# A change to a kernel

A Trainium2 kernel in Tile. Each change is traced through the code before it is run; then its result is given, and at the end why.

## The inputs

From the reference program:

~~~python
D_MODEL = 1024
BATCH = 1
SEQ = 2048
DEPTH = 1
CTX_LEN = 256
GRID_W = 64
EPS = 1e-6
NEG_INF = -1e30
GDN_HEADS = 4
GDN_DK = 128
GDN_DV = 128
GDN_QKV = GDN_HEADS * (2 * GDN_DK + GDN_DV)
GDN_WIDTH = GDN_HEADS * GDN_DV
SHORT_CONV = 5
CHUNK = 64
ATT_HEADS = 8
ATT_KV_HEADS = 2
ATT_GROUP = ATT_HEADS // ATT_KV_HEADS
ATT_HD = 64
ATT_WIDTH = ATT_HEADS * ATT_HD
ATT_KV_WIDTH = ATT_KV_HEADS * ATT_HD
WINDOW = 128
ATT_BLOCK = 128
ROPE_BASE = 10000.0
AXIS_DIM = ATT_HD // 2
STATE_SIZES = (GDN_QKV, 2 * GDN_HEADS, 2 * GDN_HEADS, ATT_KV_WIDTH, ATT_KV_WIDTH)
REST_SIZES = (GDN_WIDTH, ATT_WIDTH, ATT_WIDTH, D_MODEL, D_MODEL)
N_STATE = GDN_QKV + 4 * GDN_HEADS + 2 * ATT_KV_WIDTH
N_IN = N_STATE + GDN_WIDTH + 2 * ATT_WIDTH + 2 * D_MODEL
kernel_name = 'hybrid_gdn_swa_prefix_dit'
_drawn_inputs = setup_inputs
def setup_inputs(seed: int = 0) -> dict:
    key = jax.random.key(seed)
    ks = jax.random.split(key, 18)
    f32 = jnp.float32
    def nrm(k, shape, s):
        return jax.random.normal(k, shape, f32) * s
    x = nrm(ks[0], (BATCH, SEQ, D_MODEL), 1.0)
    c = nrm(ks[1], (BATCH, D_MODEL), 1.0)
    ctx = nrm(ks[2], (BATCH, CTX_LEN, D_MODEL), 1.0)
    c_ctx = nrm(ks[3], (D_MODEL,), 1.0)
    norm_w = 1.0 + nrm(ks[4], (DEPTH, D_MODEL), 0.02)
    w_mod = nrm(ks[5], (DEPTH, D_MODEL, 3 * D_MODEL), 0.5 * D_MODEL ** -0.5)
    b_mod = nrm(ks[6], (DEPTH, 3 * D_MODEL), 0.01)
    w_in = nrm(ks[7], (DEPTH, D_MODEL, N_IN), D_MODEL ** -0.5)
    conv_w = nrm(ks[8], (DEPTH, SHORT_CONV, GDN_QKV), SHORT_CONV ** -0.5)
    a_log = jnp.log(jax.random.uniform(ks[9], (DEPTH, 2, GDN_HEADS), f32, 1.0, 16.0))
    dt = jnp.exp(jax.random.uniform(ks[10], (DEPTH, 2, GDN_HEADS), f32, math.log(1e-3), math.log(1e-1)))
    dt_bias = dt + jnp.log(-jnp.expm1(-dt))
    gdn_norm_w = 1.0 + nrm(ks[11], (DEPTH, GDN_DV), 0.02)
    q_norm_w = 1.0 + nrm(ks[12], (DEPTH, ATT_HD), 0.02)
    k_norm_w = 1.0 + nrm(ks[13], (DEPTH, ATT_HD), 0.02)
    sink = nrm(ks[14], (DEPTH, ATT_HEADS), 0.5)
    w_proj_a = nrm(ks[15], (DEPTH, GDN_WIDTH, D_MODEL), GDN_WIDTH ** -0.5)
    w_proj_b = nrm(ks[16], (DEPTH, ATT_WIDTH, D_MODEL), ATT_WIDTH ** -0.5)
    w_out = nrm(ks[17], (DEPTH, D_MODEL, D_MODEL), D_MODEL ** -0.5)
    return {'x': x, 'c': c, 'ctx': ctx, 'c_ctx': c_ctx, 'norm_w': norm_w, 'w_mod': w_mod,
            'b_mod': b_mod, 'w_in': w_in, 'conv_w': conv_w, 'a_log': a_log, 'dt_bias': dt_bias,
            'gdn_norm_w': gdn_norm_w, 'q_norm_w': q_norm_w, 'k_norm_w': k_norm_w, 'sink': sink,
            'w_proj_a': w_proj_a, 'w_proj_b': w_proj_b, 'w_out': w_out}
def setup_inputs(seed=0):
    import zlib
    import numpy as np
    out = dict(_drawn_inputs(seed))
    spreads = {}
    factors = {'ctx': 7.737,
     'c_ctx': 3.769,
     'norm_w': 8.0,
     'b_mod': 8.0,
     'a_log': 3.843,
     'gdn_norm_w': 8.0,
     'q_norm_w': 8.0,
     'k_norm_w': 8.0,
     'sink': 8.0}
    for name, (base, spread) in spreads.items():
        noise = np.random.default_rng([zlib.crc32(name.encode()), seed]).standard_normal(out[name].shape)
        drawn = base * np.exp(spread * noise) if base else spread * noise
        out[name] = jnp.asarray(drawn.astype(out[name].dtype))
    for name, factor in factors.items():
        out[name] = (out[name] * factor).astype(out[name].dtype)
    return out
~~~

## The kernel

This version passes the check below. Parts that the changes do not touch are left out, as marked.

~~~python
from contextlib import ExitStack, nullcontext
import numpy as np
import concourse.bass as bass
import concourse.tile as tile
from concourse import mybir
F32 = mybir.dt.float32
F32R = mybir.dt.float32r
BF16 = mybir.dt.bfloat16
AF = mybir.ActivationFunctionType
ALU = mybir.AluOpType
AX = mybir.AxisListType
PSUM = bass.MemoryType.PSUM
DRAM = bass.MemoryType.DRAM
L, LC, D = 2048, 256, 1024
KT = D // 128
NB, NCB = L // 128, LC // 128
NC = NB + NCB
H = 4
EPS = 1e-6
C_ST, C_QB = 1536, 2320
C_ZA, C_ZB, C_GA, C_GB = 1808, 2832, 3344, 4368
NST = 272
VB, SB, KB = 1, 1, 1
def f32(ap):
    return ap.bitcast(F32)
def hybrid(tc, ins, out, dbg=None, upto=9):
    nc = tc.nc
    V, S, G, T = nc.vector, nc.scalar, nc.gpsimd, nc.tensor
    ctx = ExitStack()
    with ctx:
        _hybrid(ctx, tc, nc, V, S, G, T, ins, out, dbg, upto)
def _hybrid(ctx, tc, nc, V, S, G, T, ins, out, dbg, upto):
    dma = nc.sync.dma_start
    adma = nc.scalar.dma_start
    dram = ctx.enter_context(tc.tile_pool(name="dram", bufs=1, space=DRAM))
    cst = ctx.enter_context(tc.tile_pool(name="cst", bufs=1))
    pers = ctx.enter_context(tc.tile_pool(name="pers", bufs=1))
    def dscr(name, shape, dt=F32):
        return dram.tile(shape, dt, name=name)
    def mem(tag):
        if dbg is not None:
            print("MEM", tag, tile.free_sbuf_bytes_per_partition(tc))
    def dump(name, t):
        if dbg is not None and name in dbg:
            dma(dbg[name], t)
    ident = cst.tile([128, 128], F32, name="ident")
    dma(ident, ins["k_mats"][0])
    identr = cst.tile([128, 128], F32R, name="identr")
    V.tensor_copy(identr, ident)
    w_in = ins["w_in"][0]
    expo = cst.tile([128, 2], F32, name="expo")
    V.memset(expo[:, 0:1], -0.5)
    V.memset(expo[:, 1:2], 0.5)
    def rsq(o, x, j=0):
        G.tensor_tensor(o, x, expo[:, j:j + 1].to_broadcast(list(x.shape)), op=ALU.pow)
    modA = pers.tile([128, KT, 2], F32, name="modA")
    modB = pers.tile([128, KT, 2], F32, name="modB")
    silc = pers.tile([128, KT, 2], F32, name="silc")
    bg = pers.tile([128, NC, 16], F32, name="bg")
    al = pers.tile([128, 8], F32, name="al")
    dtb = pers.tile([128, 8], F32, name="dtb")
    rstd = pers.tile([128, NC], F32, name="rstd")
    beta = pers.tile([128, NC, 8], F32, name="beta")
    g = pers.tile([128, NC, 8], F32, name="g")
    ghi = pers.tile([128, NC, 8], F32R, name="ghi")
    glo = pers.tile([128, NC, 8], F32R, name="glo")
    many = lambda nm, n, shape: [dscr(f"{nm}{i}", shape) for i in range(n)]
    Ksp = dscr("Ksp", [2, 2, 128, NC * 128])
    Vsp = dscr("Vsp", [NC, 128, 2, 128])
# ... lines 70 to 92 left out
    def hpool(name, groups):
        p = tc.tile_pool(name=name, bufs=1, side="right", reuse_waits="tile")
        hpools.append(p)
        p_ = p.__enter__()
        for gi in groups:
            n = LC if gi == 4 else 512
            hh[gi] = p_.tile([128, KT, n], F32R, name=f"hh{gi}", tag=f"hh{gi}")
            hl[gi] = p_.tile([128, KT, n], F32R, name=f"hl{gi}", tag=f"hl{gi}")
        return p_
    hh, hl = {}, {}
    hA = hpool("hA", [0, 1])
    hpool("hB", [2])
    pst = {"left": None, "right": None, "n": 0}
    def psum_phase(side, **banks):
        if pst[side]:
            pst[side][0].__exit__(None, None, None)
            pst[side] = None
        if banks:
            pst["n"] += 1
            pool = tc.tile_pool(name=f"ps{pst['n']}", bufs=1, space=PSUM, side=side, reuse_waits="tile")
            pst[side] = (pool, pool.__enter__(), banks)
            for tag, n in banks.items():
                pst[side][1].tile([128, 1024 if tag == "sc" else 512], F32, name=f"{tag}_", tag=tag, bufs=n)
    def psum(tag, shape, dt=F32, name=None):
        _, p, banks = pst["left" if tag in pst["left"][2] else "right"]
        return p.tile(shape, dt, name=name or tag, tag=tag, bufs=banks[tag])
    def acc(shape, dt=F32, name="acc"):
        return psum("acc", shape, dt, name)
    psum_phase("left", acc=3)
    psum_phase("right", hps=4, kt=1)
    def hsrc(c):
        if c < NCB:
            return hh[4][:, :, c * 128:c * 128 + 128], hl[4][:, :, c * 128:c * 128 + 128]
        b = c - NCB
        o = (b % 4) * 128
        return hh[b // 4][:, :, o:o + 128], hl[b // 4][:, :, o:o + 128]
    def scalars1():
# ... lines 130 to 133 left out
        V.tensor_scalar(beta, beta, 1.0, None, op0=ALU.add)
        V.reciprocal(beta, beta)
        buf = py.tile([128, 516], F32, name="spb", tag="y", bufs=4)
# ... lines 137 to 139 left out
        S.activation(e, e, AF.Exp, scale=-1.0)
        V.tensor_scalar(d, e, 2.0, None, op0=ALU.add)
        V.reciprocal(d, d)
        V.tensor_tensor(e, e, d, op=ALU.mult)
        V.tensor_tensor(d, e, e, op=ALU.mult)
        p = py.tile([128, 512], F32, name="spp", tag="cacc")[:, 0:144].rearrange("p (c n) -> p c n", n=8)
# ... lines 146 to 149 left out
        V.tensor_tensor(p, p, e, op=ALU.mult)
        V.tensor_scalar(xx, xx, 0.0, None, op0=ALU.max)
        V.scalar_tensor_tensor(p, p, 2.0, xx, op0=ALU.mult, op1=ALU.add)
        V.tensor_tensor(g, p, al.unsqueeze(1).to_broadcast(sh), op=ALU.mult)
        V.tensor_copy(ghi, g)
        V.tensor_tensor(glo, g, f32(ghi), op=ALU.subtract)
    def decays(pool, matr, c, le, ge):
        dps = psum("gps", [128, H, 128], name="dps")
        n = 0
        for d, m in ((0, le), (1, ge)):
            for gx in (ghi, glo):
                gm = (pool.tile([128, H, 128], F32R, name="gm", bufs=2) if n < 2 else pb.tile([128, H, 128], F32R, name="gm", tag="dtl", bufs=1) if n == 2 else pb.tile([128, H, 128], F32R, name="gm", tag="st"))
# ... lines 162 to 169 left out
        dt = pb.tile([128, H, 128], F32, name="dt", tag="o")
        S.activation(dt, dps, AF.Exp)
        adma(Dsp[c], dt)
    def mod_gate(pool, ones):
        for n in range(2):
            cs_ = slice(2 * D + n * 512, 2 * D + n * 512 + 512)
            gacc = pool.tile([128, 512], F32, name="gacc", bufs=1)
            for k in range(KT):
                wm = pool.tile([128, 512], F32, name="wmg", bufs=2)
# ... lines 179 to 183 left out
            yield
            gsum = psum(f"gd{n}", [1, 512], name=f"gsum{n}")
            T.matmul(gsum, lhsT=ones[:, 0:1], rhs=gacc, start=True, stop=True)
            grow = ev.tile([1, 512], F32, name="grow", tag="rt")
# ... lines 188 to 192 left out
    def weights(src, kt, by_act=False):
        wh = wq.tile([128, KT, 128], F32R, name="wh")
        wl = wq.tile([128, KT, 128], F32R, name="wl")
        for k in range(0, kt, 4):
            wr = wq.tile([128, 4, 128], F32, name="wr", bufs=2)
            dma(wr, src[k * 128:(k + 4) * 128].rearrange("(k p) c -> p k c", p=128))
            if by_act:
                S.copy(wh[:, k:k + 4], wr)
            else:
                G.tensor_scalar(wh[:, k:k + 4], wr, 1.0, 1.0, op0=ALU.mult, op1=ALU.mult)
            V.tensor_tensor(wl[:, k:k + 4], wr, f32(wh[:, k:k + 4]), op=ALU.subtract)
        return wh, wl
    ORDER = [8, 9, 10, 11, 4, 5, 6, 7]
    if True:
        px_ = tc.tile_pool(name="p0x", bufs=4, reuse_waits="tile")
        px = px_.__enter__()
        pm_ = tc.tile_pool(name="p0m", bufs=1, side="right", reuse_waits="tile")
        pm = pm_.__enter__()
        rows = pm.tile([40, 128], F32, name="rows")
        for r, n, src in ((0, 8, ins["c"]), (8, 8, ins["c_ctx"].rearrange("(o n) -> o n", o=1)),
                          (16, 8, ins["norm_w"]), (24, 16, ins["b_mod"][:, 0:2 * D])):
            dma(rows[r:r + n], src.rearrange("o (k p) -> (o k) p", p=128))
        cols = psum("kt", [128, 40], name="cols")
        T.transpose(cols, rows, ident[0:40, 0:40])
        craw = pm.tile([128, 40], F32, name="craw")
        V.tensor_copy(craw, cols)
        cc_ = craw[:, 0:16].rearrange("p (c k) -> p k c", c=2)
        nw, bm = craw[:, 16:24], craw[:, 24:40]
        ct = pm.tile([128, KT, 2], F32, name="ct")
        S.activation(ct, cc_, AF.Tanh, scale=0.5)
        V.scalar_tensor_tensor(ct, ct, 1.0, cc_, op0=ALU.add, op1=ALU.mult)
        V.tensor_scalar(silc, ct, 0.5, None, op0=ALU.mult)
        sil4 = pm.tile([128, KT, 4], F32R, name="sil4")
        V.tensor_copy(sil4[:, :, 0:2], silc)
        V.tensor_tensor(sil4[:, :, 2:4], silc, f32(sil4[:, :, 0:2]), op=ALU.subtract)
        sel = pm.tile([4, 2], F32, name="sel")
        V.tensor_tensor(sel, ident[0:4, 0:2], ident[0:4, 2:4], op=ALU.add)
        def load_x(c):
            xt = px.tile([128, D], F32, name="xt")
            src = ins["ctx"][0, c * 128:(c + 1) * 128] if c < NCB else ins["x"][0, (c - NCB) * 128:(c - NCB + 1) * 128]
            dma(xt, src)
            return xt
        def norm_x(c, xt):
            ss = px.tile([128, 2], F32, name="ss")
            for j in range(2):
                junk = px.tile([128, 512], BF16, name="junk", bufs=1)
# ... lines 239 to 241 left out
                else:
                    junk2 = px.tile([128, 512], BF16, name="junk2", bufs=1)
# ... lines 244 to 250 left out
        modT = pm.tile([128, 16, 2], F32, name="modT")
        for j in range(2):
            mps = [psum("acc" if n == 0 else "hps", [4, 512], name=f"mps{n}") for n in range(2)]
            for k in range(KT):
                wm = pm.tile([128, D], F32, name="wm", bufs=7)
                wm_dma = dma(wm, ins["w_mod"][0, k * 128:(k + 1) * 128, j * D:j * D + D])
                wmh = pm.tile([128, D], F32R, name="wmh", bufs=2)
                wml = pm.tile([128, D], F32R, name="wml", bufs=2)
                S.copy(wmh, wm)
                V.tensor_tensor(wml, wm, f32(wmh), op=ALU.subtract)
                for w in (wmh, wml):
                    for n in range(2):
# ... lines 263 to 268 left out
            mrow = pm.tile([4, D], F32, name="mrow", tag="wm", bufs=7)
            for n in range(2):
                (V.tensor_copy if n % 2 else S.copy)(mrow[:, n * 512:n * 512 + 512], mps[n])
            mtp = psum("kt", [128, 8, 2], name="mtp")
            for i in range(8):
                T.matmul(mtp[:, i], lhsT=mrow[:, i * 128:i * 128 + 128], rhs=sel, start=True, stop=True)
# ... lines 275 to 280 left out
        def make_h(xts, hi, lo, cc):
            n = len(xts) * 128
            for k in range(0, KT, 2):
                h32 = px.tile([128, 2, 256], F32, name="h32", bufs=2)
                for i in range(2):
                    ps = psum("hps", [128, 512])
                    for j, xt in enumerate(xts):
                        T.transpose(ps[:, j * 128:(j + 1) * 128], xt[:, (k + i) * 128:(k + i + 1) * 128], ident)
                    S.activation(h32[:, i, :n], ps[:, :n], AF.Identity, scale=modA[:, k + i, cc:cc + 1],
                                 bias=modB[:, k + i, cc:cc + 1])
                G.tensor_scalar(hi[:, k:k + 2], h32[:, :, :n], 1.0, 1.0, op0=ALU.mult, op1=ALU.mult)
                V.tensor_tensor(lo[:, k:k + 2], h32[:, :, :n], f32(hi[:, k:k + 2]), op=ALU.subtract)
# ... lines 293 to 295 left out
        pa_ = tc.tile_pool(name="p1a", bufs=2, side="right", reuse_waits="tile")
        pa = pa_.__enter__()
        pw_ = tc.tile_pool(name="p1w", bufs=1, side="right", reuse_waits="tile")
        pw = pw_.__enter__()
        make_h(pre, hh[4], hl[4], 1)
        def tm_weights(col, n):
            wh = pw.tile([128, KT, NST], F32R, name="wh", tag="wh")
            wl = pw.tile([128, KT, NST], F32R, name="wl", tag="wl")
            for k in range(KT):
                wr = pw.tile([128, NST], F32, name="wr", tag="wr", bufs=3)
                dma(wr[:, :n], w_in[k * 128:(k + 1) * 128, col:col + n])
                S.copy(wh[:, k, :n], wr[:, :n])
                V.tensor_tensor(wl[:, k, :n], wr[:, :n], f32(wh[:, k, :n]), op=ALU.subtract)
            return wh[:, :, :n], wl[:, :, :n]
        def tm_dense(c, wh, wl, n):
            ps = acc([128, 512], name="tmps")
            xh, xl = hsrc(c)
            for k in range(KT):
                T.matmul(ps[:, :n], lhsT=xh[:, k], rhs=wh[:, k], start=k == 0, stop=False)
                T.matmul(ps[:, :n], lhsT=xl[:, k], rhs=wh[:, k], start=False, stop=False)
                T.matmul(ps[:, :n], lhsT=xh[:, k], rhs=wl[:, k], start=False, stop=k == KT - 1)
            return ps[:, :n]
# ... lines 318 to 322 left out
        def norm_w(pool, nm):
            wn = pool.tile([128, 2, 64], F32, name="wn", bufs=1)
            with tc.issue_after(wm_dma.ins):
                dma(wn[:, 0], ins[nm].to_broadcast([128, 64]))
            x, y = (wn[:, j].rearrange("p (a h f) -> p a h f", a=2, h=2) for j in range(2))
            G.tensor_copy(y[:, :, 0], x[:, :, 1])
            G.tensor_copy(y[:, :, 1], x[:, :, 0])
            return wn
        wn = norm_w(pa, "k_norm_w")
        def qk_norm_rope(pool, bufs, ps, nh, c, wn):
            ps = ps.rearrange("p (h d) -> p h d", d=64)
            sq = pool.tile([128, 4, 64], F32, name="sq", tag="sq", bufs=bufs)
            S.activation(sq[:, :nh], ps, AF.Square)
            ss = pool.tile([128, 4], F32, name="ssn", bufs=bufs)
# ... lines 337 to 339 left out
            xn = pool.tile([128, 4, 64], F32, name="xn", bufs=bufs)[:, :nh]
# ... lines 341 to 345 left out
            cw = pool.tile([128, 2, 64], F32, name="cw", bufs=bufs)
# ... lines 347 to 349 left out
            t2 = pool.tile([128, 4, 64], F32, name="t2", tag="sq", bufs=bufs)[:, :nh]
# ... lines 351 to 358 left out
        def state_pair(c, pss):
            vst = pa.tile([128, 2, 2, 2, 64], F32R, name="vst", bufs=VB)
            sq = pa.tile([128, 4, 64], F32, name="sq", bufs=SB)
# ... lines 362 to 368 left out
            ss = pa.tile([128, 4], F32, name="ssn")
# ... lines 370 to 372 left out
            xn = pa.tile([128, 4, 64], F32, name="xn", bufs=SB)
# ... lines 374 to 379 left out
            else:
                cw = pa.tile([128, 2, 2, 64], F32, name="cw")
# ... lines 382 to 384 left out
                t2 = pa.tile([128, 4, 64], F32, name="t2", tag="sq", bufs=SB)
# ... lines 386 to 394 left out
            kh = pa.tile([128, 4, 2, 2, 64], F32R, name="kh", bufs=KB)
# ... lines 396 to 398 left out
            ks = pa.tile([128, 2, 2, 2, 128], F32, name="ks", bufs=KB)
# ... lines 400 to 407 left out
        def q_block(pool, c, hv, ps, wn):
            y = qk_norm_rope(pool, 2, ps, 4, c, wn)
            qh = pb.tile([128, 4, 2, 64], F32R, name="qh", tag="st")
            S.copy(qh[:, :, 0], y)
            V.tensor_tensor(qh[:, :, 1], y, f32(qh[:, :, 0]), op=ALU.subtract)
            kt = psum("zt", [128, 4, 128], F32R)
            for h in range(4):
                T.transpose(kt[:, h], qh[:, h].rearrange("p x d -> p (x d)"), identr)
            qs = pb.tile([128, 4, 128], F32, name="qs", tag="o")
            S.copy(qs, f32(kt))
            adma(Qsp[c - NCB, :, hv * 4:hv * 4 + 4], qs)
        mem("p1a")
        state_pair(0, [tm_dense(c, wh, wl, NST) for c in range(NCB)])
        for gi in range(8):
# ... lines 422 to 429 left out
            if gi == 7:
                px_.__exit__(None, None, None)
                wq_ = tc.tile_pool(name="wts", bufs=2, reuse_waits="tile")
# ... lines 433 to 439 left out
    pers2_ = tc.tile_pool(name="pers2", bufs=1)
    pers2 = pers2_.__enter__()
    mats = pers2.tile([128, 5, 128], F32, name="mats")
    dma(mats, ins["k_mats"][1:6].rearrange("m p c -> p m c"))
    le, ge, gt, lt, ones = (mats[:, j] for j in range(5))
    br = pers2.tile([128, NC, 8], F32, name="br")
    brs = pers2.tile([128, NC, 8], F32, name="brs")
    npre = pers2.tile([128, NC, 8], F32, name="npre")
    suf = pers2.tile([128, NC, 8], F32, name="suf")
    tot = pers2.tile([128, NC, 8], F32, name="tot")
    ssk = pers2.tile([128, NC, H], F32, name="ssk")
    rk2 = pers2.tile([128, NC, H], F32, name="rk2")
    rin = pers2.tile([128, NC, H], F32, name="rin")
    alpha = pers2.tile([128, NB, H], F32, name="alpha")
    cw = pers2.tile([128, 12, 5], F32, name="cw")
    def fm_dense(ps, w, xh, xl, kt=KT):
        wh, wl = w
        for k in range(kt):
            T.matmul(ps, lhsT=wh[:, k], rhs=xh[:, k], start=k == 0, stop=False)
            T.matmul(ps, lhsT=wh[:, k], rhs=xl[:, k], start=False, stop=False)
            T.matmul(ps, lhsT=wl[:, k], rhs=xh[:, k], start=False, stop=k == kt - 1)
    def scalars2(pool):
# ... lines 462 to 470 left out
        V.tensor_tensor(brs, br, suf, op=ALU.mult)
        for j in range(2):
            ps = psum("zt", [72, 128])
            T.transpose(ps, br[:, j * 9:j * 9 + 9].rearrange("p c d -> p (c d)"), ident)
            bt = pool.tile([72, 128], F32, name="bt", tag="st")
# ... lines 476 to 478 left out
    ev_ = tc.tile_pool(name="ev", bufs=2, reuse_waits="tile")
    ev = ev_.__enter__()
    py_ = tc.tile_pool(name="p1y", bufs=2, reuse_waits="tile")
    py = py_.__enter__()
    pb_ = tc.tile_pool(name="p1b", bufs=2, reuse_waits="tile")
# ... lines 484 to 487 left out
    def conv(y, m, n):
        a = py.tile([128, 512], F32, name="cacc")[:, :n]
        S.activation(a, y[:, 0:n], AF.Copy, scale=cw[:, m, 0:1])
        for t in range(1, 5):
            V.scalar_tensor_tensor(a, y[:, t:t + n], cw[:, m, t:t + 1], a, op0=ALU.mult, op1=ALU.add)
        S.activation(y[:, 0:n], a, AF.Tanh, scale=0.5)
        last_conv[0] = V.scalar_tensor_tensor(a, y[:, 0:n], 1.0, a, op0=ALU.add, op1=ALU.mult)
        return a
    def decay_of(h, c0, nn):
        dt = pb.tile([128, 4, 128], F32, name="dtl", bufs=1)[:, :nn]
        dma(dt, Dsp[c0:c0 + nn, :, h].rearrange("c p i -> p c i"))
        return dt
    def spill_blocks(d, t, c0, nn, h):
        for b in range(2):
            r = slice(b * 64, b * 64 + 64)
            dma(Nsp[d][c0:c0 + nn, h, b].rearrange("c r i -> r c i"), t[r, :, r])
        dma(offsp[d][c0:c0 + nn, :, h].rearrange("c r i -> r c i"), t[64:128, :, 0:64])
    def finish(m, z, c0, n):
# ... lines 506 to 510 left out
        if m < 4:
            dma(qTsp[h, :, b0 * 128:b0 * 128 + n], z)
            kT = pb.tile([128, 4, 128], F32, name="kTl", tag="st")
# ... lines 514 to 519 left out
        if m < 8:
            dt = decay_of(h, c0, nn)
            for j in range(nn):
                junk = pb.tile([128, 128], BF16, name="junk", bufs=1)
# ... lines 524 to 528 left out
            p = pb.tile([128, 4, 128], F32, name="p", tag="o")[:, :nn]
# ... lines 530 to 534 left out
        if m >= 4:
            st = pb.tile([128, 4, 128], F32, name="st")[:, :nn]
            S.copy(st, ps[:, :nn])
            spill((ksp if m < 8 else vsp)[c0:c0 + nn, :, h], st)
        if 4 <= m < 8:
# ... lines 540 to 542 left out
            pt = pb.tile([128, 4, 128], F32, name="pt", tag="o")[:, :nn]
            S.copy(pt, pps[:, :nn])
            spill_blocks(0, pt, c0, nn, h)
    def qkv(order, after, w=None, beside=()):
        w = w or weights(w_in[:, order[0] * 128:order[0] * 128 + 128], KT)
        beside = iter(beside)
        for mi, m in enumerate(order):
# ... lines 550 to 552 left out
            for si, (xh, xl, c0, n) in enumerate(segs):
                ps = acc([128, 512], name="lps")[:, :n]
                fm_dense(ps, w, xh, xl)
                y = py.tile([128, 516], F32, name="y", bufs=4)
# ... lines 557 to 589 left out
    dc_ = tc.tile_pool(name="decay", bufs=1, side="right", reuse_waits="tile")
    dc = dc_.__enter__()
    def all_decays():
        matr = ev.tile([128, 4, 128], F32R, name="matr", tag="rt")[:, 0:2]
        V.tensor_copy(matr, mats[:, 2:4])
        scalars1()
        for c in range(NC):
            decays(dc, matr, c, le, ge)
            yield
# ... lines 599 to 603 left out
    def q_pass(pool):
        wn = norm_w(pool, "q_norm_w")
        for hv in range(2):
            wh = pool.tile([128, KT, 256], F32R, name="qwh", bufs=1)
            wl = pool.tile([128, KT, 256], F32R, name="qwl", bufs=1)
            col = C_QB + hv * 256
            for k in range(0, KT, 2):
                wr = wq.tile([128, 2, 256], F32, name="wrq", tag="wr")
# ... lines 612 to 618 left out
    with tc.tile_pool(name="q_pass", bufs=2, side="right", reuse_waits="tile") as pq:
        jobs = q_pass(pq)
        qkv([0, 1, 2, 3], None, None, jobs)
        for _ in jobs:
            pass
    bs_ = tc.tile_pool(name="base", bufs=1, side="right", reuse_waits="tile")
    bs = bs_.__enter__()
    def runs(chunks):
        out = []
        for i, c in enumerate(chunks):
            if out and c == out[-1][1] + out[-1][2]:
                out[-1][2] += 1
            else:
                out.append([i, c, 1])
        return out
    def base(si, npool, pool, fr, bk):
        n = 8 * len(fr)
        h1 = max(32, n)
        N = npool.tile([128, 64, 64], F32, name="N")
        nb = npool.tile([128, 64], F32, name="nb")
# ... lines 639 to 653 left out
        A = N[0:h1 + n]
        for m in range(1, 63):
            tmp = pool.tile([128, 1376], F32, name="btmp")
# ... lines 657 to 662 left out
        for q in range(4):
            r, w = slice(q * 16, q * 16 + 16), 64 - q * 16
            G.affine_select(A[:, r, q * 16:], A[:, r, q * 16:], pattern=[[1, 16], [-1, w]], base=0,
                            channel_multiplier=0, compare_op=ALU.is_gt, fill=0.0)
        V.memset(A.rearrange("p r c -> p (r c)")[:, ::65], 1.0)
        for d, chunks in ((0, fr), (1, bk)):
            p0 = d * h1
            dma(Xset[d][si].rearrange("c h b r j -> (c h b) (r j)"), N[p0:p0 + n].rearrange("p r j -> p (r j)"))
            for ci, c in enumerate(chunks):
                Xsp[d][c] = Xset[d][si][ci]
        yield 1
    def base4(fr, bk):
        N = bs2.tile([128, 64, 64], F32, name="N")
        nb = bs2.tile([128, 64], F32, name="nb")
        buf = bs2.tile([128, 1376], F32, name="btmp")
        X = buf[:, 0:1024].rearrange("p (r s) -> p r s", s=16)
# ... lines 679 to 699 left out
        for d, chunks in ((0, fr), (1, bk)):
            for ci, c in enumerate(chunks):
                for q in range(4):
                    p0 = q * 32 + d * 16 + ci * 8
                    dma(X4sp[d, ci, q], X[p0:p0 + 8])
    def rest(ev, m, by_act):
        col, dst, mm = ((C_ZA, zasp, m) if m < 4 else (C_ZB, zbsp, m - 4) if m < 8 else
                        (C_GA, gasp, m - 8) if m < 16 else (C_GB, gbsp, m - 16))
        w = weights(w_in[:, col + mm * 128:col + mm * 128 + 128], KT, by_act)
        return w, dst, mm
    def rest_run(ev, job, m, gi):
        w, dst, mm = job
        ps = acc([128, 512], name="rps")
        fm_dense(ps, w, hh[gi], hl[gi])
        t = ev.tile([128, 512], F32, name="rt", bufs=2)
        S.activation(t, ps, AF.Tanh, scale=0.5)
        if m < 8:
            V.scalar_tensor_tensor(t, t, 1.0, ps, op0=ALU.add, op1=ALU.mult)
        (dma if m < 8 else adma)(dst[gi][mm], t)
    BESIDE = 15
    PACE = -1
    NWO = 5
    LAT = lambda *cs: [NCB + c for c in cs]
    mem("p1b q")
    pb_.__exit__(None, None, None)
    py_.__exit__(None, None, None)
    psum_phase("right", mg0=1, mg1=1, og=1, gd0=1, gd1=1)
    def gates(ms, gis, beside=(), by_act=False):
        beside = iter(beside)
        job = rest(ev, ms[0], by_act)
        for i, m in enumerate(ms):
            for j, gi in enumerate(gis):
                rest_run(ev, job, m, gi)
                if j == 0:
                    nxt = rest(ev, ms[i + 1], by_act) if i + 1 < len(ms) else None
                    next(beside, None)
            job = nxt
    bs2_ = tc.tile_pool(name="base2", bufs=1, reuse_waits="tile")
    bs2 = bs2_.__enter__()
    with tc.tile_pool(name="gate", bufs=1, reuse_waits="tile") as gp:
        gates(list(range(24)), (2, 3), mod_gate(gp, ones), by_act=True)
    LAST = (LAT(14, 15), LAT(0, 1))
    for si, (fr, bk, np_) in enumerate((([0, 1] + LAT(*range(0, 6)), [0, 1] + LAT(*range(10, 16)), bs),
                                        (LAT(*range(6, 14)), LAT(*range(2, 10)), bs2))):
        with tc.issue_after(last_conv[0].ins):
            for _ in base(si, np_, bs2, fr, bk):
                pass
# ... lines 747 to 752 left out
    def paced(i):
        return tc.issue_after(units_done[i]) if 0 <= i < len(units_done) else nullcontext()
    def att_consts(pool):
        kc = pool.tile([128, 2, 2, LC], F32R, name="kc")
        for h in range(2):
            dma(f32(kc[:, h]), Ksp[h, :, :, 0:LC].rearrange("x p t -> p x t"))
        vc = pool.tile([128, NCB, 2, 128], F32R, name="vc")
        dma(f32(vc), Vsp[0:NCB].rearrange("c p h x -> p c h x"))
        band = pool.tile([128, 9, 128], F32, name="band", bufs=1)
        G.memset(band, 0.0)
# ... lines 763 to 765 left out
        sk = pool.tile([128, 2, 8], F32, name="sk")
        dma(sk[:, 0], ins["sink"].to_broadcast([128, 8]))
        V.tensor_scalar(sk[:, 1], sk[:, 0], -1.0, None, op0=ALU.mult)
        return kc, vc, sk, band
    def attention(pool, big, blocks, cc):
        kc, vc, sk, band = cc
        def queries(n):
            lo_b, hi_b = max(n - 1, 0), min(n + 1, NB - 1)
            nw_ = hi_b - lo_b + 1
            W = nw_ * 128
            t0 = (NCB + lo_b) * 128
            qT = pool.tile([128, 8, 128], F32R, name="qT")
            dma(f32(qT), Qsp[n])
            kw = big.tile([128, 2, 2, 384], F32R, name="kw")
            for h in range(2):
                dma(f32(kw[:, h, :, :W]), Ksp[h, :, :, t0:t0 + W].rearrange("x p t -> p x t"))
            vw = pool.tile([128, 3, 2, 128], F32R, name="vw", bufs=2)
            dma(f32(vw[:, :nw_]), Vsp[NCB + lo_b:NCB + hi_b + 1].rearrange("c p h x -> p c h x"))
            return kw, vw, qT, nw_
        def scores(n, kv, qq):
            kw, vw, qT, nw_ = qq
            W = nw_ * 128
            p = big.tile([128, 4, 640], F32, name="pr", bufs=3)
            sm = pool.tile([128, 4, 4], F32, name="sm", bufs=3)
            for h in range(4):
                ps = psum("sc", [128, 1024])
                o = 512 - W
                hd = kv * 4 + h
                q = qT[:, hd]
                T.matmul(ps[:, o:512], lhsT=q, rhs=kw[:, kv, 0, :W], start=True, stop=False)
                T.matmul(ps[:, o:512], lhsT=q, rhs=kw[:, kv, 1, :W], start=False, stop=True)
                T.matmul(ps[:, 512:768], lhsT=q, rhs=kc[:, kv, 0], start=True, stop=False)
                T.matmul(ps[:, 512:768], lhsT=q, rhs=kc[:, kv, 1], start=False, stop=True)
                s_ = p[:, h, :W + 256]
                b0 = 128 if n == 0 else 640 if n == NB - 1 else 0
                V.tensor_tensor_reduce(s_, ps[:, o:768], band[:, b0:b0 + W + 256], -0.125, sk[:, 1, hd:hd + 1],
                                       ALU.add, ALU.min, sm[:, h, 1:2])
                S.activation(s_, s_, AF.Exp, scale=-1.0, bias=sm[:, h, 1:2], accum_out=sm[:, h, 2:3])
            es = pool.tile([128, 4], F32, name="es")
            V.tensor_tensor(es, sm[:, :, 1], sk[:, 0, kv * 4:kv * 4 + 4], op=ALU.add)
            S.activation(es, es, AF.Exp)
            V.tensor_tensor(es, es, sm[:, :, 2], op=ALU.add)
# ... lines 808 to 812 left out
        def weighted(n, kv, qq, p):
            kw, vw, qT, nw_ = qq
            szb = pool.tile([64, 4, 128], F32, name="szb", bufs=1)
            gate = lambda t: t[n // 4][kv * 2:kv * 2 + 2, :, n % 4 * 128:n % 4 * 128 + 128].rearrange(
                "m (e d) t -> d (m e) t", e=2)
            dma(szb, gate(zbsp))
            av = psum("av", [128, 4, 128])
            nk = nw_ + NCB
            for kb in range(nk):
                pt = psum("pt", [128, 4, 128])
                for h in range(4):
                    T.transpose(pt[:, h], p[:, h, kb * 128:kb * 128 + 128], ident)
                ph = big.tile([128, 4, 128], F32R, name="ph")
                S.copy(ph, pt)
                pl = pool.tile([128, 4, 128], F32R, name="pl")
                V.tensor_tensor(pl, pt, f32(ph), op=ALU.subtract)
                v = vw[:, kb, kv] if kb < nw_ else vc[:, kb - nw_, kv]
                T.matmul(av, lhsT=v, rhs=ph, start=kb == 0, stop=False)
                last = T.matmul(av, lhsT=v, rhs=pl, start=False, stop=kb == nk - 1)
            units_done.append(last.ins)
            t = pool.tile([64, 4, 128], F32, name="avt", bufs=1)
            S.copy(t, av[64:128])
            V.tensor_tensor(t, av[0:64], t, op=ALU.add)
            G.tensor_tensor(t, t, szb, op=ALU.mult)
            dma(gate(ybsp), t)
        units = [(n, kv) for n in blocks for kv in range(2)]
        qs, pr = {}, {}
        def start(i):
            n, kv = units[i]
            if n not in qs:
                qs[n] = queries(n)
            pr[i] = scores(n, kv, qs[n])
        AHEAD = 2
        for i in range(AHEAD):
            start(i)
        for i, (n, kv) in enumerate(units):
            if i + AHEAD < len(units):
                start(i + AHEAD)
            weighted(n, kv, qs[n], pr.pop(i))
    def in_step(products):
        first = None
        for h in range(H):
            for p in products:
                with tc.issue_after(first.ins) if first else nullcontext():
                    i = p(h)
                first = i
    def merge(pool, cs):
        hs = range(H)
        Xs, offs, tp = [], [], []
        for d, c in enumerate(cs):
            X = pool.tile([128, H, 128], F32, name=f"mx{d}", bufs=2)
            G.memset(X, 0.0)
            if c in LAST[d]:
                x4 = pool.tile([128, 4, H, 16], F32, name="x4")
                for b in range(2):
                    bs_ = slice(b * 64, b * 64 + 64)
                    for q in range(4):
                        dma(x4[bs_, q], X4sp[d, LAST[d].index(c), q, b::2].rearrange("h r s -> r h s"))
# ... lines 871 to 875 left out
            off = pool.tile([128, H, 64], F32, name=f"moff{d}", bufs=2)
# ... lines 877 to 879 left out
        for d in range(2):
            tps = psum(f"mg{d}", [128, H, 128], name="mtp")
            for h in hs:
                if d == 0:
                    T.transpose(tps[:, h], Xs[0][:, h], ident)
                else:
                    T.transpose(tps[:, h, 64:128], Xs[1][64:128, h], ident[64:128, 64:128])
            tp.append(tps)
        brb = [br[:, c, d * 4:d * 4 + 4].unsqueeze(2).to_broadcast([128, H, 64]) for d, c in enumerate(cs)]
        y0, y1 = offs[0], pool.tile([128, H, 64], F32, name="my1")
        W, X = pool.tile([128, H, 128], F32, name="mw", bufs=2), Xs[1]
        S.copy(W, tp[0])
        V.tensor_tensor(y1[64:128], tp[1][64:128, :, 64:128], brb[1][64:128], op=ALU.mult)
        yps = [psum(f"mg{d}", [128, H, 128], name="myp") for d in range(2)]
        in_step([lambda h: T.matmul(yps[0][0:64, h, 0:64], lhsT=offs[0][64:128, h], rhs=W[64:128, h, 64:128],
                                    start=True, stop=True),
                 lambda h: T.matmul(yps[1][64:128, h, 0:64], lhsT=offs[1][64:128, h], rhs=y1[64:128, h],
                                    start=True, stop=True)])
        V.tensor_tensor(y0[0:64], yps[0][0:64, :, 0:64], brb[0][0:64], op=ALU.mult)
        S.copy(y1[0:64], yps[1][64:128, :, 0:64])
        eps_ = [psum(f"mg{d}", [128, H, 128], name="mep") for d in range(2)]
        in_step([lambda h: T.matmul(eps_[0][0:64, h, 0:64], lhsT=Xs[0][0:64, h, 0:64], rhs=y0[0:64, h],
                                    start=True, stop=True),
                 lambda h: T.matmul(eps_[1][64:128, h, 0:64], lhsT=y1[0:64, h], rhs=X[0:64, h, 0:64],
                                    start=True, stop=True)])
        S.activation(W[0:64, :, 64:128], eps_[0][0:64, :, 0:64], AF.Copy, scale=-1.0)
        S.activation(X[64:128, :, 0:64], eps_[1][64:128, :, 0:64], AF.Copy, scale=-1.0)
        return W, X
    def scan_consts(pool):
        gw = pool.tile([128, 1], F32, name="gw")
        dma(gw, ins["gdn_norm_w"][0].rearrange("(p o) -> p o", o=1))
        V.tensor_scalar(gw, gw, 0.5, None, op0=ALU.mult)
        al2 = pool.tile([128, NB, H], F32, name="al2")
        V.tensor_tensor(al2, alpha, alpha, op=ALU.mult)
        V.tensor_scalar(al2, al2, 1.0 / 128, None, op0=ALU.mult)
        return gw, al2
    def finalize(pool, b, o, cs, d):
        gw, al2 = cs
        ss = pool.tile([128, H], F32, name="fss", bufs=2)
        for h in range(H):
            junk = pool.tile([128, 128], BF16, name="fjunk")
# ... lines 921 to 925 left out
        V.tensor_tensor(o, o, ss.unsqueeze(2).to_broadcast([128, H, 128]), op=ALU.mult)
        sza = pool.tile([128, H, 128], F32, name="sza", bufs=2)
        dma(sza, zasp[b // 4][:, :, b % 4 * 128:b % 4 * 128 + 128].rearrange("h p t -> p h t"))
        def rest():
            ps = psum(f"mg{1 - d}", [128, H, 128], name="fps")
            for h in range(H):
                T.transpose(ps[:, h], o[:, h], ident)
            V.scalar_tensor_tensor(sza, ps, gw, sza, op0=ALU.mult, op1=ALU.mult)
            dma(yasp[b // 4][:, :, b % 4 * 128:b % 4 * 128 + 128].rearrange("h p t -> p h t"), sza)
        return rest
    def scan(pool, pool2, cs):
        state = [None, None]
        orders = ([0, 1] + LAT(*range(NB)), [1, 0] + LAT(*range(NB - 1, -1, -1)))
        seen = set()
        late = []
        def bc(t, d, c):
            return t[:, c, d * 4:d * 4 + 4].unsqueeze(2).to_broadcast([128, H, 128])
        def chain(d, st, W):
            c = orders[d][st]
            last = st == NC - 1
            k4 = pool.tile([128, H, 128], F32, name=f"k4{d}", bufs=2)
            if not last:
                dma(k4, ksp[c])
            x = pool.tile([128, H, 128], F32, name=f"x{d}", bufs=2)
# ... lines 950 to 952 left out
            if S0 is not None:
                kT4 = pool.tile([128, H, 128], F32, name=f"kT{d}")
                dma(kT4, kTsp[:, :, c * 128:(c + 1) * 128].rearrange("h p t -> p h t"))
                ps = psum(f"gd{d}", [128, H, 128], name="ksps")
                for h in range(H):
                    T.matmul(ps[:, h], lhsT=kT4[:, h], rhs=S0[:, h], start=True, stop=True)
                for h in range(H):
                    V.scalar_tensor_tensor(x[:, h], ps[:, h], npre[:, c, d * 4 + h:d * 4 + h + 1], x[:, h],
                                           op0=ALU.mult, op1=ALU.add)
            vps = psum(f"gd{d}", [128, H, 128], name="vps")
            for h in range(H):
                T.matmul(vps[:, h], lhsT=W[:, h], rhs=x[:, h], start=True, stop=True)
            if not last:
                v3 = pool.tile([128, H, 128], F32, name=f"v3{d}")
                V.tensor_tensor(v3, vps, bc(brs, d, c), op=ALU.mult)
            v2 = None
            if c >= NCB:
                v2 = pool.tile([128, H, 128], F32, name=f"v2{d}", bufs=2)
                for h in range(H):
                    S.activation(v2[:, h], vps[:, h], AF.Copy, scale=br[:, c, d * 4 + h:d * 4 + h + 1])
            if not last:
                sps = psum(f"gd{d}", [128, H, 128], name="sps")
                for h in range(H):
                    T.matmul(sps[:, h], lhsT=k4[:, h], rhs=v3[:, h], start=True, stop=True)
                S1 = pool.tile([128, H, 128], F32, name=f"S{d}", bufs=2)
# ... lines 978 to 985 left out
        def output(d, st, S0, v2):
            c = orders[d][st]
            b = c - NCB
            qT4 = pool2.tile([128, H, 128], F32, name=f"qT{d}", bufs=2)
            dma(qT4, qTsp[:, :, b * 128:(b + 1) * 128].rearrange("h p t -> p h t"))
            qd = pool2.tile([128, H, 128], F32, name=f"qd{d}", bufs=2)
            dma(qd, QDsp[b])
            sgn = 1 if d == 0 else -1
            G.affine_select(qd, qd, pattern=[[0, H], [sgn, 128]], base=0, channel_multiplier=-sgn,
                            compare_op=ALU.is_ge, fill=0.0)
            aps = psum("og", [128, H, 128], name="aps")
            for h in range(H):
                T.matmul(aps[:, h], lhsT=qT4[:, h], rhs=S0[:, h], start=True, stop=True)
            oa = pool2.tile([128, H, 128], F32, name=f"oa{d}", bufs=2)
            if b in seen:
                dma(oa, osp[b].rearrange("p (h d) -> p h d", d=128))
                for h in range(H):
                    V.scalar_tensor_tensor(oa[:, h], aps[:, h], npre[:, c, d * 4 + h:d * 4 + h + 1], oa[:, h],
                                           op0=ALU.mult, op1=ALU.subtract)
            else:
                V.tensor_tensor(oa, aps, bc(npre, d, c), op=ALU.mult)
            ops_ = psum("og", [128, H, 128], name="ops")
            for h in range(H):
                T.matmul(ops_[:, h], lhsT=qd[:, h], rhs=v2[:, h], start=True, stop=True)
            V.tensor_tensor(oa, ops_, oa, op=ALU.subtract)
            if b in seen:
                late.append((b, oa, d))
# ... lines 1013 to 1015 left out
        W = merge(pool, [orders[d][0] for d in range(2)])
        for st in range(NC):
# ... lines 1018 to 1020 left out
            if st + 1 < NC:
                W = merge(pool, [orders[d][st + 1] for d in range(2)])
# ... lines 1023 to 1029 left out
    with tc.tile_pool(name="scan", bufs=1, side="right", reuse_waits="tile") as scp:
        scl_ = tc.tile_pool(name="scan2", bufs=1, reuse_waits="tile")
        scl = scl_.__enter__()
        cs = scan_consts(scl)
        gates(list(range(4)), (1, 0))
        with tc.high_priority(tc.cur_priority):
            scan(scp, scl, cs)
        gates(list(range(4, BESIDE)), (1, 0))
# ... lines 1038 to 1040 left out
    def proj_w():
        wp.extend([hA.tile([128, 4, D], F32R, name=f"wp{x}", tag=f"h{x}{a}") for x in "hl"] for a in range(2))
        for j in range(2):
            cs_ = slice(j * 512, j * 512 + 512)
            for a, nm in enumerate(("w_proj_a", "w_proj_b")):
                wh, wl = wp[a]
                for k in range(4):
                    wr = wq.tile([128, 512], F32, name="wpr", tag="wr", bufs=2)
                    dma(wr, ins[nm][0, k * 128:k * 128 + 128, cs_])
                    S.copy(wh[:, k, cs_], wr)
                    G.tensor_tensor(wl[:, k, cs_], wr, f32(wh[:, k, cs_]), op=ALU.subtract)
            yield
    def load_y(pool, gi):
        yy = []
        for src, po, tags in ((yasp, wq, ("wh", "wl")), (ybsp, pool, ("ybh", "ybl"))):
            hs, ls = [], []
            for k in range(4):
                if k % 2 == 0:
                    yh = po.tile([128, 2, 512], F32R, name="yh", tag=tags[0])
                    yl = po.tile([128, 2, 512], F32R, name="yl", tag=tags[1])
                yr = wq.tile([128, 512], F32, name="yr", tag="wr", bufs=2)
                dma(yr, src[gi][k])
                S.copy(yh[:, k % 2], yr)
                V.tensor_tensor(yl[:, k % 2], yr, f32(yh[:, k % 2]), op=ALU.subtract)
                hs.append(yh[:, k % 2])
                ls.append(yl[:, k % 2])
            yy.append((hs, ls))
        return yy
    def project(pool, wp, gi, yy=None, first=-99):
        yy = yy or load_y(pool, gi)
        for m in range(KT):
            i = first + m
            us = []
            ms = slice(m * 128, m * 128 + 128)
            for j, tsp in enumerate((gasp, gbsp)):
                ps = acc([128, 512], name="pps")
                (wh, wl), (hs, ls) = wp[j], yy[j]
                with paced(i):
                    for k in range(4):
                        T.matmul(ps, lhsT=wh[:, k, ms], rhs=hs[k], start=k == 0, stop=False)
                        T.matmul(ps, lhsT=wh[:, k, ms], rhs=ls[k], start=False, stop=False)
                        T.matmul(ps, lhsT=wl[:, k, ms], rhs=hs[k], start=False, stop=k == 3)
                if j == 0:
                    t = ev.tile([128, 512], F32, name="ta", tag="rt", bufs=2)
                else:
                    t = pool.tile([128, 512], F32, name="tb")
                dma(t, tsp[gi][m])
                V.scalar_tensor_tensor(t, t, 1.0, ps, op0=ALU.add, op1=ALU.mult)
                us.append(t)
            (V if gi == 3 else G).tensor_tensor(us[0], us[0], us[1], op=ALU.add)
            dma(ysp[gi][:, m], us[0])
    psum_phase("left")
    psum_phase("right")
    psum_phase("left", acc=1)
    psum_phase("right", sc=2, pt=2, av=1)
    al_ = tc.tile_pool(name="attl", bufs=2, reuse_waits="tile")
    al = al_.__enter__()
    ar_ = tc.tile_pool(name="attr", bufs=2, side="right", reuse_waits="tile")
    ar = ar_.__enter__()
    attention(al, ar, [4 * gi + j for gi in (1, 2, 0, 3) for j in range(4)], att_consts(al))
    gates(list(range(BESIDE, 24)), (1, 0))
    wp = []
    halves = proj_w()
    with tc.tile_pool(name="proj", bufs=2, reuse_waits="tile") as pj:
        next(halves)
        yy = load_y(pj, 1)
        next(halves)
        for j, gi in enumerate((1, 2, 0)):
            project(pj, wp, gi, yy, 8 * j + 8 + PACE)
            yy = None
        mem("r2")
        psum_phase("right")
        psum_phase("left")
        psum_phase("left", acc=8)
        p_last = tc.cur_priority
        project(pj, wp, 3)
    ar_.__exit__(None, None, None)
    al_.__exit__(None, None, None)
    with tc.tile_pool(name="p4r", bufs=2, side="right", reuse_waits="tile") as pr4, \
            tc.tile_pool(name="p4", bufs=2, reuse_waits="tile") as p4:
        halves = [2 * gi + j for gi in (1, 2, 0, 3) for j in range(2)]
        def load_half(i):
            pool = pr4 if i % 2 == 0 else p4
            yh = pool.tile([128, KT, 256], F32R, name=f"yh{i % 2}", bufs=1)
            yl = pool.tile([128, KT, 256], F32R, name=f"yl{i % 2}", bufs=1)
            for k in range(0, KT, 2):
                yr = pr4.tile([128, 2, 256], F32, name="yq")
                adma(yr, ysp[halves[i] // 2][:, k:k + 2, halves[i] % 2 * 256:halves[i] % 2 * 256 + 256])
                S.copy(yh[:, k:k + 2], yr)
                V.tensor_tensor(yl[:, k:k + 2], yr, f32(yh[:, k:k + 2]), op=ALU.subtract)
            return yh, yl
        woh, wol = [], []
        with tc.high_priority(tc.cur_priority - p_last):
            yy = load_half(0)
            for k in range(KT):
                if k < NWO:
                    pool = pr4 if k < 2 else p4
                    woh.append(pool.tile([128, D], F32R, name=f"woh{k}", bufs=1))
                    wol.append(pool.tile([128, D], F32R, name=f"wol{k}", bufs=1))
                else:
                    if (k - NWO) % 2 == 0:
                        wo4 = hA.tile([128, 4, D], F32R, name="wo4", tag=("hh0", "hl0")[(k - NWO) // 2])
                    woh.append(wo4[:, (k - NWO) % 2 * 2])
                    wol.append(wo4[:, (k - NWO) % 2 * 2 + 1])
                for n in range(2):
                    ns = slice(n * 512, n * 512 + 512)
                    wr = pr4.tile([128, 512], F32, name="wor", bufs=4)
                    adma(wr, ins["w_out"][0, k * 128:(k + 1) * 128, ns])
                    S.copy(woh[k][:, ns], wr)
                    G.tensor_tensor(wol[k][:, ns], wr, f32(woh[k][:, ns]), op=ALU.subtract)
        gbc = p4.tile([128, D], F32, name="gbc", bufs=1)
        dma(gbc, gsp.to_broadcast([128, D]))
        for i, hb in enumerate(halves):
            yh, yl = load_half(i) if i else yy
            tiles = [(tb, n, acc([128, 512], name="ops")) for tb in range(2) for n in range(2)]
            def products(tb, n, ps, ks):
                sl = slice(tb * 128, tb * 128 + 128)
                ns = slice(n * 512, n * 512 + 512)
                for k in ks:
                    T.matmul(ps, lhsT=yh[:, k, sl], rhs=woh[k][:, ns], start=k == 0, stop=False)
                    T.matmul(ps, lhsT=yh[:, k, sl], rhs=wol[k][:, ns], start=False, stop=False)
                    T.matmul(ps, lhsT=yl[:, k, sl], rhs=woh[k][:, ns], start=False, stop=k == KT - 1)
            if i == 0:
                for t in tiles:
                    products(*t, range(NWO))
            for tb, n, ps in tiles:
                products(tb, n, ps, range(NWO if i == 0 else 0, KT))
                b = hb * 2 + tb
                ns = slice(n * 512, n * 512 + 512)
                if n == 0:
                    xr = p4.tile([128, D], F32, name="xr")
                    dma(xr, ins["x"][0, b * 128:(b + 1) * 128])
                t = p4.tile([128, 512], F32, name="og")
# ... lines 1174 to 1183 left out
    wq_.__exit__(None, None, None)
    psum_phase("left")
def constants():
    i = np.arange(128)
# ... lines 1188 to 1192 left out
    cols = np.tile(np.arange(64, dtype=np.float32), L // 64)
# ... lines 1194 to 1200 left out
_INS = ["x", "c", "ctx", "c_ctx", "norm_w", "w_mod", "b_mod", "w_in", "conv_w", "a_log", "dt_bias",
        "gdn_norm_w", "q_norm_w", "k_norm_w", "sink", "w_proj_a", "w_proj_b", "w_out"]
def kernel(**inputs):
    import concourse.bacc as bacc
    from concourse.bass_utils import run_bass_kernel_spmd
    nc = bacc.Bacc("TRN2", target_bir_lowering=False, num_devices=1)
    arrays, aps = {}, {}
    host = {n: np.ascontiguousarray(inputs[n]) for n in _INS}
    host.update(constants())
    for n, a in host.items():
        arrays[f"in_{n}_dram"] = a
        aps[n] = nc.dram_tensor(f"in_{n}_dram", a.shape, mybir.dt.from_np(a.dtype), kind="ExternalInput").ap()
    o = nc.dram_tensor("out_0_dram", (1, L, D), F32, kind="ExternalOutput").ap()
    with tile.TileContext(nc, schedule_with_timeline_sim=True) as tc:
        hybrid(tc, aps, o)
    r = run_bass_kernel_spmd(nc, [arrays], core_ids=[0])
    return r.results[0]["out_0_dram"]
~~~

## The check

Each version is built for the chip and then run in the instruction-level simulator with its race detector on. The run must end, and the outputs must be finite and agree with the reference within bounds. A version can fail by a data race, a semaphore race, a deadlock, NaN or inf, wrong values, a read of memory that it has not written, or a refusal by the build. The simulator fills memory that was never written with NaN and refuses most reads of bytes that still belong to an earlier tile. Tile gives a tile its slot at its first write; tiles of one tag take their slots in the order in which the code first writes them, while other ready work may be reordered; a deadlock over slots is found when the kernel is built.

## Change 1, to the kernel above

~~~diff
--- before.py
+++ after.py
@@ -818,17 +818,29 @@
             dma(szb, gate(zbsp))
             av = psum("av", [128, 4, 128])
             nk = nw_ + NCB
-            for kb in range(nk):
-                pt = psum("pt", [128, 4, 128])
-                for h in range(4):
-                    T.transpose(pt[:, h], p[:, h, kb * 128:kb * 128 + 128], ident)
-                ph = big.tile([128, 4, 128], F32R, name="ph")
-                S.copy(ph, pt)
-                pl = pool.tile([128, 4, 128], F32R, name="pl")
-                V.tensor_tensor(pl, pt, f32(ph), op=ALU.subtract)
-                v = vw[:, kb, kv] if kb < nw_ else vc[:, kb - nw_, kv]
-                T.matmul(av, lhsT=v, rhs=ph, start=kb == 0, stop=False)
-                last = T.matmul(av, lhsT=v, rhs=pl, start=False, stop=kb == nk - 1)
+            for kb0 in range(0, nk, 2):
+                kbs = range(kb0, min(kb0 + 2, nk))
+                pts = [psum("pt", [128, 4, 128]) for _ in kbs]
+                if len(kbs) == 2:
+                    last = None
+                    for x in range(2):
+                        for h in range(4):
+                            for half in range(2):
+                                j = x ^ half
+                                r, kb = slice(half * 64, half * 64 + 64), kbs[j]
+                                with tc.issue_after(last.ins) if last else nullcontext():
+                                    last = T.transpose(pts[j][:, h, r], p[r, h, kb * 128:kb * 128 + 128], ident[r, r])
+                else:
+                    for h in range(4):
+                        T.transpose(pts[0][:, h], p[:, h, kb0 * 128:kb0 * 128 + 128], ident)
+                for kb, pt in zip(kbs, pts):
+                    ph = big.tile([128, 4, 128], F32R, name="ph")
+                    S.copy(ph, pt)
+                    pl = pool.tile([128, 4, 128], F32R, name="pl")
+                    V.tensor_tensor(pl, pt, f32(ph), op=ALU.subtract)
+                    v = vw[:, kb, kv] if kb < nw_ else vc[:, kb - nw_, kv]
+                    T.matmul(av, lhsT=v, rhs=ph, start=kb == 0, stop=False)
+                    last = T.matmul(av, lhsT=v, rhs=pl, start=False, stop=kb == nk - 1)
             units_done.append(last.ins)
             t = pool.tile([64, 4, 128], F32, name="avt", bufs=1)
             S.copy(t, av[64:128])
~~~

### Trace

1. The diff has one hunk, inside `weighted`.
- `for kb0 in range(0, nk, 2)` with `kbs` replaces the walk over single blocks.
- `pts = [...]` takes one or two tiles of PSUM tag `pt` (bufs=2, one 2 KiB bank each).
- For a pair, eight whole transposes become sixteen half transposes. Each has 64 input partitions and a [128, 64] output, with `ident[r, r]` as identity. They are chained by `tc.issue_after(last.ins)`.
- For a lone block, the old four transposes remain.
- The `ph`, `pl`, `av` part runs once per `kb` in an inner loop. `last` is now also assigned by transposes.

2. Trip counts. `nk = nw_ + NCB`. At n=0 and n=15, `nw_` is 2 and nk is 4, so kbs are (0,1) and (2,3). In the middle `nw_` is 3 and nk is 5, giving (0,1), (2,3) and the lone block 4. `min(kb0 + 2, nk)` stops at 5, and the largest column read is 4*128+128 = 640, the width of `p`. `start=kb == 0` and `stop=kb == nk - 1` still fall on the first and last products into `av`, whose order stays kb ascending. Indices close.

3. Coverage of the output. With `j = x ^ half`:
- x=0: half 0 writes `pts[0][:, h, 0:64]` from p partitions 0-63, and half 1 writes `pts[1][:, h, 64:128]` from p partitions 64-127.
- x=1: half 0 writes `pts[1][:, h, 0:64]`, and half 1 writes `pts[0][:, h, 64:128]`.

Over h=0..3 each of the two tiles gets all 4*128 columns on 128 partitions. The value is in.T times a 64x64 identity block, which is the transpose of that half. `ident[64:128, 64:128]` is a true identity block on the same partitions as its data. Nothing unwritten is left for `S.copy(ph, pt)`, and finite values come out right if the writes land.

4. Operand legality. The input starts at partition 0 or 64 with K=64, and the output starts at partition 0 with 128 rows. The printed line in `merge`, `T.transpose(tps[:, h, 64:128], Xs[1][64:128, h], ident[64:128, 64:128])`, has the same shape. The input and identity start on the same partition, and the outputs are fp32 words. Each half transpose clears written-bits over its bank, but no later write accumulates in `pt`, and cleared bits leave the data alone. Legal.

5. Slots of `pt`. Does holding two tiles at once block? Two slots exist. Pair (0,1) takes both, and pair (2,3) first writes `pts[0]` once its slot's earlier readers `S.copy(ph, pt)` and `V.tensor_tensor(pl, pt, ...)` are finished. Those readers depend only on transposes already issued and on `ph`/`pl` slots (2 each) freed by the `av` products. The chain begins with `last = None`, so its first half transpose has no edge, and later edges point backwards within sixteen instructions. No cycle appears. The lone block takes one slot; the next unit's pair waits likewise.

6. `units_done.append(last.ins)`: after any trip the inner loop sets `last` to the second `av` product, so the appended instruction is still the final matmul. `paced` sees the same meaning. Closes.

7. Row tiles and banks. The half transposes of partitions 0-63 and 64-127 occupy different row groups of the array, and both use all 128 output columns. The Trainium skill, on the tensor engine, states that matmuls on different row tiles run concurrently, starting about 4 ns apart, and that starts and ends follow program order. On PSUM it states that different row tiles may not write one bank at the same time, that hardware does not arbitrate, and that software must synchronise them.

Let A be the bank of `pts[0]` and B the bank of `pts[1]`. The sequence is:
- x=0, h=0: row 0 to A, row 64 to B; the same for h=1, h=2, h=3.
- x=1, h=0: row 0 to B, row 64 to A; the same for h=1, h=2, h=3.

Within each (x, h) the two neighbours go to different banks, which is clean. Inside one x, each row tile stays with its own bank, also clean.

8. The turn from x=0 to x=1. Instruction 8 is row 64 into B (h=3, columns 64:128). Instruction 9 is row 0 into B (h=0, columns 0:64). They are neighbours on the queue, in different row tiles and the same bank, on all four quadrants. Does something hold 9 until 8 has completed? Row tile 0 is freed by instruction 7, which started about one issue step before 8, so 9 may stream while 8 is still writing B.

The only added edge is `with tc.issue_after(last.ins)`, which gives a NoSync edge on one engine: issue order, with no semaphore wait. The columns are disjoint, but the collision rule goes by bank and quadrant, not address. The builder gives two TensorE instructions queue order only, and that is not enough across row tiles.

9. Is there another closing line? Instruction 10 is row 64 into A, following instruction 7, row 0 into A. Again only queue order stands between them. The readers `S.copy` and `V.tensor_tensor` come after all sixteen, so no cross-engine wait on them falls in the middle. The slot wait on bank reuse precedes the first writes, not the turn. Each bank thus receives writes from both row tiles with no completion wait between them, in every pair of every unit.

10. Contrast with `in_step`. Its two products share one row tile per call (rows 64:128 in the first, 0:64 in the second) and use separate PSUM tiles, so that printed use does not create the condition in step 8.

11. The lone block uses all 128 rows, and so do the `av` products (`v` and `ph` span 128 partitions). They need both row groups and write other banks, or banks whose readers were awaited. The cross-engine reads of A and B are covered by tracked dependencies.

12. Weighing: shapes, values, slots and pacing close. One fault remains, the turn at x=0 to x=1, where two row tiles write one `pt` bank with nothing but issue order between them; it recurs for every pair. The forecast is a PSUM bank conflict reported as a data race. The remaining doubt is whether the simulated overlap at that turn is seen.

Verdict before the run: it fails with a data race (chance of passing: 27 in 100).

### Result

The version failed with a data race.

~~~text
PsumBankConflict: PSUM bank conflict (core 0): PE WRITE(pt_14330) and the earlier PE WRITE(pt_14330) both use PSUM bank 6, partitions 0-31, and nothing orders them: the earlier instruction is PE instruction #6584 and engine PE is only synchronized with PE instructions through #6566. PSUM collision: two Tensor Engine matmuls from different row tiles (stationary operands at SBUF partitions 64 and 0, tiling mode 64x128) write the same PSUM bank quadrant (partitions 0-127 and 0-127) without ordering. The PE array runs different row tiles of one tiling mode concurrently; on trn2 this is NRT error 1004 (PSUM_COLLISION) at 4 or more fp32 columns per matmul and silently wrong sums at 1-2 columns.
Prior Instruction I-14338 :  PE Matmult out=[dt.float32@pt_14330_set+448:[[512, 128], [1, 64]]] in=[dt.float32@ident_63_set+8256:[[128, 64], [1, 64]], dt.float32@pr_14199_set+165888:[[2560, 64], [1, 128]]] start_tensor_calc=True stop_tensor_calc=True is_transpose=True tile_size=(64, 128) tile_position=(64, 0) 
Current Instruction I-14339 :  PE Matmult out=[dt.float32@pt_14330_set:[[512, 128], [1, 64]]] in=[dt.float32@ident_63_set:[[128, 64], [1, 64]], dt.float32@pr_14199_set+128:[[2560, 64], [1, 128]]] start_tensor_calc=True stop_tensor_calc=True is_transpose=True tile_size=(64, 128) tile_position=(0, 0) 
~~~

## Trying a fix

Steps 8 and 9 found this: I-14338 (row 64, `pt_14330` offset 448, h=3) and I-14339 (row 0, offset 0, h=0) are the x=0 to x=1 turn in bank 6, with PE synchronized only through #6566. A repair must keep each bank to one row tile, since `issue_after` adds no completion wait.

~~~diff
--- before.py
+++ after.py
@@ -830,13 +830,18 @@
                                 r, kb = slice(half * 64, half * 64 + 64), kbs[j]
                                 with tc.issue_after(last.ins) if last else nullcontext():
-                                    last = T.transpose(pts[j][:, h, r], p[r, h, kb * 128:kb * 128 + 128], ident[r, r])
+                                    last = T.transpose(pts[half][:, h, j * 64:j * 64 + 64], p[r, h, kb * 128:kb * 128 + 128], ident[r, r])
                 else:
                     for h in range(4):
                         T.transpose(pts[0][:, h], p[:, h, kb0 * 128:kb0 * 128 + 128], ident)
-                for kb, pt in zip(kbs, pts):
+                for j, kb in enumerate(kbs):
                     ph = big.tile([128, 4, 128], F32R, name="ph")
-                    S.copy(ph, pt)
                     pl = pool.tile([128, 4, 128], F32R, name="pl")
-                    V.tensor_tensor(pl, pt, f32(ph), op=ALU.subtract)
+                    if len(kbs) == 2:
+                        parts = [(slice(i * 64, i * 64 + 64), pts[i][:, :, j * 64:j * 64 + 64]) for i in range(2)]
+                    else:
+                        parts = [(slice(0, 128), pts[0])]
+                    for r, pt in parts:
+                        S.copy(ph[:, :, r], pt)
+                        V.tensor_tensor(pl[:, :, r], pt, f32(ph[:, :, r]), op=ALU.subtract)
                     v = vw[:, kb, kv] if kb < nw_ else vc[:, kb - nw_, kv]
                     T.matmul(av, lhsT=v, rhs=ph, start=kb == 0, stop=False)
~~~

Each `pt` tile now takes one row tile's halves of both blocks, so no turn changes the row tile within a bank. Across pairs, a slot is rewritten only after its readers, which waited for its writes. The 64-column parts rebuild `ph` and `pl` in the old query order; tile counts and sizes stay. The new risk is twice the copies and subtractions per paired block, taking turns on two banks; tracked dependencies should order them, so a pass is likely. Chance of passing: 88 in 100.

The patched version passed the check.

The run confirms the cause and that the two edits of its one hunk, the outputs of the transposes and the reads of them, work together; neither was run alone, nor was the patched version run on a chip. The patch cures the fault: the half transposes keep their adjacent row tiles and `issue_after` chain. It gives up the single copy and subtraction per paired block for two of each. "A repair must keep each bank to one row tile" is too strong: a completion wait at both crossings would also serve.

## Why change 1 failed

The rule that decides the case stands in the Trainium skill's PSUM page: different row tiles may not write one bank × quadrant at the same time, and software must synchronise them. Before the change each transpose took all 128 rows, one row tile, so queue order was enough.

A chip would be harmed: that page measured error 1004 at 4 or more columns per matmul, and each half transpose writes 64 (not run).

The trace in hindsight. Step 8 decided it: "Instruction 8 is row 64 into B" against instruction 9, "row 0 into B", are the two that the message sets against each other. The count behind it holds: sixteen half transposes per pair, eight before the turn.

Step 9's crossing of instructions 7 and 10 in bank A is likely a second instance, since it has the same shape, but no message names it. The patched version has neither crossing. Step 12's doubt, whether the overlap at the turn is seen, is settled for the simulator.

To carry over. When transposes or matmuls are split into row tiles, list for each quadrant of each PSUM bank which row tiles write it over the whole sequence, the turn between loop trips included. An issue-order edge between two row tiles is not a completion wait.
